# A change to a kernel

A Trainium2 kernel in raw Bass. Each change is traced through the code before it is run; then its result is given, and at the end why.

## The inputs

From the reference program:

~~~python
D_MODEL = 1024
BATCH = 1
SEQ = 256
DEPTH = 1
ROPE_THETA = 10000.0
NORM_EPS = 1e-6
Q_BLOCK = 128
MLA_HEADS = 8
MLA_NOPE_DIM = 64
MLA_ROPE_DIM = 32
MLA_QK_DIM = MLA_NOPE_DIM + MLA_ROPE_DIM
MLA_V_DIM = 64
MLA_Q_LORA = 768
MLA_KV_LORA = 256
MLA_WIDTH = MLA_HEADS * MLA_V_DIM
DIFF_HEADS = 4
DIFF_HEAD_DIM = 64
DIFF_V_DIM = 2 * DIFF_HEAD_DIM
DIFF_WIDTH = DIFF_HEADS * DIFF_V_DIM
N_BRANCHES = 2
IN_WIDTH = MLA_Q_LORA + MLA_KV_LORA + MLA_ROPE_DIM + 3 * DIFF_WIDTH + N_BRANCHES * D_MODEL
N_EXPERTS = 32
TOP_K = 4
D_EXPERT = D_MODEL
SWIGLU_ALPHA = 1.702
SWIGLU_LIMIT = 7.0
kernel_name = 'hybrid_mla_diffattn_gated_moe'
~~~

The reference program's inputs, by name, type and shape:

~~~text
x: float32 [1, 256, 1024]
attn_norm: float32 [1, 1024]
w_in: float32 [1, 1024, 4640]
mla_q_lat_norm: float32 [1, 768]
mla_kv_lat_norm: float32 [1, 256]
mla_w_uq: float32 [1, 768, 768]
mla_w_ukv: float32 [1, 256, 1024]
mla_q_norm: float32 [1, 96]
mla_k_norm: float32 [1, 96]
diff_q_norm: float32 [1, 64]
diff_k_norm: float32 [1, 64]
diff_lambda_q1: float32 [1, 64]
diff_lambda_k1: float32 [1, 64]
diff_lambda_q2: float32 [1, 64]
diff_lambda_k2: float32 [1, 64]
diff_subln: float32 [1, 128]
w_branch_mla: float32 [1, 512, 1024]
w_branch_diff: float32 [1, 512, 1024]
w_out: float32 [1, 1024, 1024]
ffn_norm: float32 [1, 1024]
w_router: float32 [1, 1024, 32]
b_router: float32 [1, 32]
w_mlp1: float32 [1, 32, 1024, 2048]
b_mlp1: float32 [1, 32, 2048]
w_mlp2: float32 [1, 32, 1024, 1024]
b_mlp2: float32 [1, 32, 1024]
~~~

## The kernel

This version passes the check below. Parts that the changes do not touch are left out, as marked.

~~~python
import math
from contextlib import ExitStack
import numpy as np
import concourse.bass as bass
from concourse import mybir
F32 = mybir.dt.float32
F32R = mybir.dt.float32r
I32 = mybir.dt.int32
ALU = mybir.AluOpType
ACT = mybir.ActivationFunctionType
AX = mybir.AxisListType
P = 128
SEQ, D = 256, 1024
NM = SEQ // P
KD = D // P
EPS = 1e-6
HA, NOPE, ROPE_A, VA = 8, 64, 32, 64
QK_A = NOPE + ROPE_A
Q_LORA, KV_LORA = 768, 256
KQ, KKV = Q_LORA // P, KV_LORA // P
HD, DD = 4, 64
SUB, DV = 2 * HD, 2 * DD
WA, WD = HA * VA, HD * DV
LAMBDA_INIT = 0.8 - 0.6 * math.exp(-0.3 * 0)
E, TOP_K, F = 32, 4, D
# ... lines 26 to 35 left out
HALF = 512
# ... lines 37 to 42 left out
ONCE = (3, 6)
# ... lines 44 to 49 left out
FAR = 1024.0
# ... lines 51 to 63 left out
HEAD = head_chunks()
NHEAD = len(HEAD)
# ... lines 66 to 68 left out
def slot_of(n):
    if n - NHEAD in ONCE:
        return WIDE + ONCE.index(n - NHEAD)
    return ring_place(n) % WIDE
def lap_of(n):
    return 1 if n - NHEAD in ONCE else ring_place(n) // WIDE + 1
# ... lines 75 to 81 stand in the diff
            return ctx.enter_context(nc.sbuf_tensor(name, [parts, cols], dt))
        sems = {}
        def sem(name):
            if name not in sems:
                sems[name] = ctx.enter_context(nc.semaphore(name))
            return sems[name]
        with nc.sbuf_tensor("ring_s", [P, RING * SLOT], F32R) as ring_s, \
             nc.sbuf_tensor("feat_s", [P, KD * SEQ], F32R) as feat_s:
            pass
        ring = sb("ring", RING * SLOT)
        feat_r = sb("feat_r", KD * SEQ)
        acc_r = sb("acc_r", NM * D)
        tok_r = sb("tok_r", NM * D)
# ... lines 95 to 101 left out
        qkd_r, soft_r = late_r[:, 0:NM * 2 * WD], late_r[:, NM * 2 * WD:]
        v3 = lambda t, a: t.rearrange("p (a b) -> p a b", a=a)
        acc = v3(acc_r[:], NM)
# ... lines 105 to 112 left out
        dv, va = v3(v_r[:, 0:NM * WD], NM), v_r[:, NM * WD:].rearrange("p (m h d) -> p m h d", m=NM, h=HA)
        latT = v3(latT_r, KQ + KKV)
        o_raw = latT_r.rearrange("p (m h d) -> p m h d", m=NM, h=SUB)
        dqkT = v3(tok_r[:], SUB)
# ... lines 117 to 123 stand in the diff
        b1_sb, b2_sb = qkT_r[0:E, 0:2 * F], qkT_r[0:E, 2 * F:2 * F + D]
        hot_0 = 3 * D
        onehot = qkT_r[:, hot_0:hot_0 + NM * P].rearrange("p (m e s) -> p m e s", m=NM, e=2)
        gated = qkT_r[:, hot_0 + NM * P:hot_0 + 2 * NM * P].rearrange("p (m e s) -> p m e s", m=NM, e=2)
        gatedT = qkT_r[:, hot_0 + 2 * NM * P:hot_0 + 3 * NM * P]
        pick = qkT_r[0:E, hot_0 + 3 * NM * P:hot_0 + 3 * NM * P + P].rearrange("p (e s) -> p e s", e=2)
        xT = v3(feat_r[:, 0:KD * P], KD)
        glu, sig, lin, act_out = (v3(gate_r[:, i * D:(i + 1) * D], 2) for i in range(4))
        aT = [v3(soft_r[:, i * HALF:(i + 1) * HALF], 4) for i in range(2)]
        y_sb = soft_r[:, D:2 * D]
        fold = sb("fold", E)
# ... lines 135 to 141 stand in the diff
        eye32 = sb("eye32", COLS, parts=E)
        place, weight = sb("place", NM * COLS), sb("weight", NM * COLS)
        place_v, weight_v = v3(place[:], NM), v3(weight[:], NM)
        eps = sb("eps", 1)
        ssq = sb("ssq", 64)
        rstd = sb("rstd", 64)
# ... lines 148 to 150 left out
        logit_v = v3(logit[:], NM)
# ... lines 152 to 154 left out
        chosen, expd = sb("chosen", NM * E), sb("expd", NM * E)
        chosen_v, expd_v = v3(chosen[:], NM), v3(expd[:], NM)
        negtop, gsum, grec = sb("negtop", NM), sb("gsum", NM), sb("grec", NM)
# ... lines 158 to 161 left out
        bank = [ctx.enter_context(nc.psum_tensor(f"bank{i}", [P, HALF], F32)) for i in range(8)]
        landed = [sem(f"landed{s}") for s in range(WIDE + len(ONCE))]
        head_landed = [sem(f"head_landed{s}") for s in range(HEAD_RING)]
        ring_used = sem("ring_used")
# ... lines 166 to 184 left out
        def load_expert_chunk(eng, n, c, pair):
            eng.dma_start(slot(n), expert_w[pair, c]).then_inc(landed[slot_of(n)], 16)
        def gain(ap, n):
            return ap.rearrange("(a n) -> a n", a=1).broadcast_to([P, n])
        tab_v = tab.rearrange("p (m c) -> p m c", m=NM)
        def norm_rotate(eng, name, qk, m, n, width, r, gains, rot, tab0, tmp):
# ... lines 191 to 197 left out
            tt = eng.tensor_tensor
            tt(t4, t4, r.unsqueeze(2).broadcast_to([P, 2 * n, width]), ALU.mult).then_inc(sem(f"{name}_normed"), 1)
            eng.wait_ge(sem(f"{name}_normed"), m + 1)
            for i in range(2):
                g = gains[:, i * width:(i + 1) * width].unsqueeze(1).broadcast_to([P, n, width])
                tt(t4[:, i * n:(i + 1) * n], t4[:, i * n:(i + 1) * n], g, ALU.mult).then_inc(sem(f"{name}_scaled"), 1)
            eng.wait_ge(sem(f"{name}_scaled"), 2 * m + 2)
            for dst, x_, by in ((a, x1, cos), (b, x2, sin), (c, x2, cos), (d, x1, sin)):
                tt(dst, x_, by, ALU.mult).then_inc(sem(f"{name}_rotated"), 1)
# ... lines 207 to 211 left out
        def _(sp):
# ... lines 213 to 219 left out
                    sp.dma_start(rows_sb[:], rows).then_inc(sem("small_landed"), 16)
# ... lines 221 to 224 left out
            def load_pair(i, pair, cycle):
                for c in range(JOB_CHUNKS):
# ... lines 227 to 240 left out
                    elif place == 1:
                        sp.wait_ge(sem("qka_turned"), HA)
                        sp.wait_ge(sem("o_turned"), 4)
                    else:
                        sp.wait_ge(ring_used, min(NHEAD - HEAD_RING + 2 * (place - EXTRA + 1), NHEAD))
# ... lines 246 to 251 left out
            for i in range(2 * NM):
                m, c = i % 2, slice((i // 2) * HALF, (i // 2 + 1) * HALF)
                sp.wait_ge(sem("acc_added"), 4 * (PAIRS - 1) + i + 1)
                sp.dma_start(out[m * P:(m + 1) * P, c], acc[:, m, c]).then_inc(sem("stored"), 16)
# ... lines 256 to 258 left out
            with sp.Fori(1, ROUNDS) as r:
                with sp.If(most > r * SLOTS):
# ... lines 261 to 264 left out
                    for m in range(NM):
                        sp.dma_start(out[m * P:(m + 1) * P, :], acc[:, m]).then_inc(sem("stored"), 16)
# ... lines 267 to 269 left out
        def _(pool):
            pool.memset(ident[:], 0.0).then_inc(sem("const_set"), 1)
            pool.memset(before[:], 1.0).then_inc(sem("const_set"), 1)
            pool.memset(ones[:], 1.0).then_inc(sem("const_set"), 1)
            pool.memset(mask[:], 0.0).then_inc(sem("const_set"), 1)
            pool.memset(eye32[:], 0.0).then_inc(sem("const_set"), 1)
            pool.memset(eps[:], EPS).then_inc(sem("const_set"), 1)
            pool.memset(weight[:], 0.0).then_inc(sem("const_set"), 1)
            pool.memset(fold[:], 0.0).then_inc(sem("const_set"), 1)
# ... lines 279 to 281 left out
            for c in (0, 2 * P):
                pool.affine_select(out=mask[:, c:c + P], in_=mask[:, c:c + P], compare_op=ALU.is_ge, fill=-BIG,
                                   base=0, pattern=[[-1, P]], channel_multiplier=1).then_inc(sem("tables_ready"), 1)
            pool.affine_select(out=before[:], in_=before[:], compare_op=ALU.is_gt, fill=0.0, base=0,
                               pattern=[[1, P]], channel_multiplier=-1).then_inc(sem("tables_ready"), 1)
            pool.affine_select(out=eye32[:, 0:ROUNDS * E], in_=eye32[:, 0:ROUNDS * E], compare_op=ALU.not_equal,
                               fill=1.0, base=0, pattern=[[0, ROUNDS], [-1, E]], channel_multiplier=1)\
                .then_inc(sem("tables_ready"), 1)
            for q in range(4):
                pool.affine_select(out=fold[:], in_=fold[:], compare_op=ALU.not_equal, fill=1.0, base=-E * q,
                                   pattern=[[-1, E]], channel_multiplier=1).then_inc(sem("folded"), 1)
                pool.wait_ge(sem("folded"), q + 1)
            pool.iota(iota[:], pattern=[[1, SLOTS]], base=int(FAR), channel_multiplier=0,
                      allow_small_or_imprecise_dtypes=True).then_inc(sem("tables_ready"), 1)
# ... lines 296 to 299 left out
            for m in range(NM):
                r = rstd[:, 40 + HD * m:40 + HD * (m + 1)].unsqueeze(2).broadcast_to([P, HD, DV])
                pool.tensor_tensor(o_b[:, m], o_b[:, m], r, ALU.mult).then_inc(sem("ob_normed"), 1)
            pool.wait_ge(sem("sub_gain_scaled"), 1)
            for m in range(NM):
# ... lines 305 to 310 stand in the diff
                return pe.transpose(dst, src, ident[0:rows, 0:rows])
            def arrive(n):
                pe.wait_ge(head_landed[n % HEAD_RING], 16 * (n // HEAD_RING + 1))
            def split_part(banks, n, ks, ms=range(NM)):
                name, k0, nk, _, cols = HEAD[n]
                i = SPLIT.index(n)
                first = 4 if name == "w_ba" else 0
                kmax = KD if name in ("w_in", "w_out") else 4
                pe.wait_ge(sem("lo_ready"), 2 * i + (2 if ks[-1] == k0 + nk - 1 else 1))
                hi, lo = (v3(v, nk) for v in split_views(i))
                for m in ms:
                    for k in ks:
                        for left, right in ((0, hi), (0, lo), (1, hi)):
                            mm = pe.matmul(banks[m][:, 0:cols], featT[left][:, first + k, m * P:(m + 1) * P], right[:, k - k0, :],
                                           start=(k == 0 and left == 0 and right is hi),
# ... lines 326 to 331 stand in the diff
            pe.wait_ge(sem("ident_ready"), 1)
            for m in range(NM):
                pe.wait_ge(sem("xg_ready"), m + 1)
                for k in range(KD):
                    mm = turn(bank[2 * m + k // 4][:, (k % 4) * P:(k % 4 + 1) * P], xn[:, m, k * P:(k + 1) * P])
# ... lines 337 to 364 left out
            for i in range(KQ // 2):
# ... lines 366 to 372 left out
                mm.then_inc(ring_used, 1)
# ... lines 374 to 382 left out
            mm.then_inc(ring_used, 1)
# ... lines 384 to 438 left out
                mm.then_inc(sem("o_turned"), 1)
# ... lines 440 to 482 left out
            for m in range(NM):
# ... lines 484 to 486 left out
                mm.then_inc(sem("o_turned"), 1)
            split_product((bank[4], bank[5]), (chunk_index("w_bd", 0, HALF),))
            pe.wait_ge(sem("featT_ready"), 8)
            def turn_half(src, h, done, ready):
                for m in range(NM):
                    pe.wait_ge(ready, 2 * h + m + 1)
                    for i in range(4):
                        k = 4 * h + i
                        mm = turn(bank[4 + 2 * h + m][:, i * P:(i + 1) * P], src[:, m, k * P:(k + 1) * P])
                    mm.then_inc(done, 1)
            split_product((bank[0], bank[1]), (chunk_index("w_ba", 0, 0),))
            split_part((bank[2], bank[3]), chunk_index("w_ba", 0, HALF), range(HD), (0,))
            turn_half(merged, 0, sem("merged_turned"), sem("merged_ready"))
            split_part((bank[2], bank[3]), chunk_index("w_ba", 0, HALF), range(HD), (1,))
            n = chunk_index("w_out", 0, 0)
            pe.wait_ge(sem("featT_ready"), 10)
            split_part((bank[0], bank[1]), n, range(KD // 2), (0,))
            turn_half(merged, 1, sem("merged_turned"), sem("merged_ready"))
# ... lines 505 to 542 stand in the diff
                                   skip_group_check=True)
                mm.then_inc(sem("counts"), 1)
                for m in range(NM):
                    mm = turn(bank[2][0:E, SEQ + m * P:SEQ + (m + 1) * P], weight_v[:, m, 0:E])
                mm.then_inc(sem("weights_turned"), 1)
            def gather():
                for k in range(KD):
                    for m in range(NM):
                        mm = pe.matmul(bank[6 + k // 4][:, (k % 4) * P:(k % 4 + 1) * P], t_sb[:, m, k * P:(k + 1) * P],
                                       onehot[:, m].rearrange("p e s -> p (e s)"),
                                       start=(m == 0), stop=(m == 1), skip_group_check=True)
                    if k % 4 == 3:
                        mm.then_inc(sem("gathered"), 1)
# ... lines 556 to 567 left out
            def pair(i, cycle, first=False, second=False):
                j = 2 * cycle + i
                for f in range(2):
                    if not (first and f == 0):
                        if not first:
                            pe.wait_ge(sem("acc_added"), 4 * j - 2 + 2 * f)
                        start_u(f, j)
                    for k in range(KD):
                        if f == 0 and k % 4 == 0:
                            pe.wait_ge(sem("xT_copied"), 2 * j + k // 4 + 1)
# ... lines 578 to 587 stand in the diff
                            pe.wait_ge(sem("act_ready0"), j + 1)
                            turn_act(0)
                for k in range(KD):
                    if k % 4 == 0:
# ... lines 592 to 602 left out
                    if k % 2:
                        mm.then_inc(ring_used, 1)
# ... lines 605 to 613 left out
                    if k == 3:
                        pe.wait_ge(sem("aT_copied1"), j + 1)
                        pe.wait_ge(sem("onehot_ready"), j + 2)
# ... lines 617 to 621 left out
                for h in range(2):
                    pe.wait_ge(sem(f"y_copied{h}"), j + 1)
                    for m in range(NM):
                        if second:
                            pe.matmul(bank[2 * h + m][:], weightT[:, m * P:(m + 1) * P], b2_sb[:, h * HALF:(h + 1) * HALF],
# ... lines 627 to 635 stand in the diff
                pair(0, j)
                pair(1, j)
            most = pe.value_load(fullest_i[0:1, 0:1], min_val=0, max_val=SEQ)
            with pe.Fori(1, ROUNDS) as r:
# ... lines 640 to 644 left out
        def _(act):
            act.dma_start(g_attn, gain(attn_norm, D)).then_inc(sem("gain_landed"), 16)
# ... lines 647 to 652 left out
            def split_hi(i):
                n = SPLIT[i]
                act.wait_ge(head_landed[n % HEAD_RING], 16 * (n // HEAD_RING + 1))
                if i >= BUFFERS:
                    act.wait_ge(ring_used, SPLIT[i - BUFFERS] + 1)
                _, _, nk, _, cols = HEAD[n]
                act.copy(split_views(i)[0], head_slot(n, nk * cols)).then_inc(sem("hi_ready"), 1)
# ... lines 660 to 669 left out
            act.activation(ssq[:, 0:NM], ssq[:, 0:NM], ACT.Sqrt, bias=eps[:], scale=1.0 / D).then_inc(sem("x_rooted"), 1)
# ... lines 671 to 675 left out
            for u, c0 in enumerate((O_Q, O_Q + Q_LORA // 2, O_KV)):
                split_hi(2 * u + 3)
                act.wait_ge(ring_used, chunk_index("w_in", 4, c0) + 1)
# ... lines 679 to 691 left out
            act.activation(ssq[:, 4:6], ssq[:, 4:6], ACT.Sqrt, bias=eps[:], scale=1.0 / Q_LORA).then_inc(sem("lat_rooted"), 1)
            act.activation(ssq[:, 6:8], ssq[:, 6:8], ACT.Sqrt, bias=eps[:], scale=1.0 / KV_LORA).then_inc(sem("lat_rooted"), 1)
            split_hi(9)
            act.wait_ge(ring_used, chunk_index("w_in", 4, O_DQ) + 1)
# ... lines 696 to 737 left out
            for m in range(NM):
                if m:
                    act.wait_ge(sem("qka_summed"), m)
                act.activation(squares, qka[:, m].rearrange("p a b -> p (a b)"), ACT.Square).then_inc(sem("qka_squared"), 1)
            act.wait_ge(sem("qka_summed"), NM)
            for m in range(NM):
                act.activation(rstd[:, 16 * m + 8:16 * m + 24], ssq[:, 16 * m + 8:16 * m + 24], ACT.Sqrt, bias=eps[:],
                               scale=1.0 / QK_A).then_inc(sem("qka_rooted"), 1)
# ... lines 746 to 748 left out
            def oT_copy(i):
                act.wait_ge(sem("o_turned"), i + 1)
                act.wait_ge(ring_used, chunk_index("w_bd", 0, 0))
                k = 4 * (i // 2)
                act.copy(featT[0][:, k:k + 4, (i % 2) * P:(i % 2 + 1) * P], v3(bank[i][:], 4)).then_inc(sem("featT_hi"), 1)
            def exps(s):
# ... lines 755 to 757 left out
                for m in range(NM):
                    c = slice(0, P) if m == 0 else slice(P, 3 * P)
                    act.activation(probs[:, s % 2, c], scored[:, s % 2, c], ACT.Exp, bias=nmax[:, 2 * s + m:2 * s + m + 1],
                                   accum_out=sums[:, 2 * s + m:2 * s + m + 1]).then_inc(sem("exped"), 1)
            def probsT_copy(s):
# ... lines 763 to 765 left out
                act.copy(probsT[:, s % 2], bank[2 + s % 2][:, 0:3 * P]).then_inc(sem("probsT_copied"), 1)
            def gates_copy(s):
                if s % 4 == 3:
                    g = s // 4
                    act.wait_ge(ring_used, chunk_index("w_in", 4, O_GATE + g * HALF) + 1)
                    for m in range(NM):
                        act.activation(gates[:, m, g * HALF:(g + 1) * HALF], bank[6 + m][:], ACT.Copy,
                                       scale=rstd[:, m:m + 1]).then_inc(sem("gates_copied"), 1)
            act.wait_ge(sem("lat_ready"), 4)
            for lo, hi in ((0, SUB), (SUB, SUB + HA)):
                if lo:
                    for p_ in range(0, HA, 2):
                        i = QKA_ORDER[p_]
                        act.wait_ge(sem("qka_turned"), p_ + 1)
                        act.copy(qkaT[0:QK_A, 2 * i:2 * i + 2, :], v3(bank[p_][0:QK_A, :], 2)).then_inc(sem("qkaT_copied0"), 1)
                for s in range(lo, hi + 1):
                    if s < hi:
                        exps(s)
                    if s == 0:
                        act.wait_ge(ring_used, chunk_index("w_in", 4, O_DV) + 1)
# ... lines 786 to 795 left out
                    if s == SUB + 1:
                        for m in range(NM):
                            act.wait_ge(sem("ob_diffed"), m + 1)
                            act.activation(tok_r[:, m * WD:(m + 1) * WD], o_b[:, m].rearrange("p a b -> p (a b)"),
                                           ACT.Square).then_inc(sem("ob_squared"), 1)
                    if s == SUB + 3:
                        act.wait_ge(sem("ob_summed"), NM)
                        act.activation(ssq[:, 40:40 + 2 * HD], ssq[:, 40:40 + 2 * HD], ACT.Sqrt, bias=eps[:],
                                       scale=1.0 / DV).then_inc(sem("ob_rooted"), 1)
            act.wait_ge(sem("scores"), SUB + HA)
# ... lines 806 to 812 stand in the diff
                act.activation(gates[:, m], gates[:, m], ACT.Sigmoid).then_inc(sem("gates_ready"), 1)
            oT_copy(2)
            oT_copy(3)
# ... lines 816 to 824 left out
            load_expert_chunk(act, NHEAD + ONCE[0], ONCE[0], 0)
            split_hi(26)
            split_hi(27)
            def tT_copy(i):
# ... lines 829 to 859 stand in the diff
            def pair(j, first=False):
                for f in range(2):
                    act.wait_ge(sem(f"glu_ready{f}"), j + 1)
                    act.activation(sig[:, f], glu[:, f], ACT.Sigmoid, scale=ALPHA).then_inc(sem(f"sig_ready{f}"), 1)
                    act.wait_ge(sem(f"act_turned{f}"), j + 1)
                    act.wait_ge(ring_used, JOB_CHUNKS * j + NHEAD)
                    act.copy(aT[f], v3(bank[6 + f][:], 4)).then_inc(sem(f"aT_copied{f}"), 1)
                act.wait_ge(sem("gated_turned"), j + 1)
                if not first:
                    act.wait_ge(sem("scattered"), 4 * j)
                else:
                    act.wait_ge(sem("weights_turned"), 1)
# ... lines 872 to 878 stand in the diff
            with act.Fori(1, PAIRS) as j:
                pair(j)
            act.wait_ge(sem("counted"), 1)
            most = act.value_load(fullest_i[0:1, 0:1], min_val=0, max_val=SEQ)
# ... lines 883 to 887 left out
        def _(dve):
            chain = [0]
            def link(ins):
                chain[0] += 1
                ins.then_inc(sem("dve_chain"), 1)
                dve.wait_ge(sem("dve_chain"), chain[0])
            tt, ts, stt = dve.tensor_tensor, dve.tensor_scalar, dve.scalar_tensor_tensor
            dve.memset(logit_v[:, :, E:], -SENTINEL).then_inc(sem("sentinels"), 1)
            dve.wait_ge(sem("gain_landed"), 16)
            for m in range(NM):
                dve.wait_ge(sem(f"x_landed{m}"), 16)
                tt(xn[:, m], acc[:, m], g_attn, ALU.mult).then_inc(sem("xg_ready"), 1)
            def split_lo(i, halves=(0, 1)):
# ... lines 901 to 904 left out
                for a in halves:
                    c = slice(a * nk * cols // 2, (a + 1) * nk * cols // 2)
                    tt(lo[:, c], head_slot(n, nk * cols)[:, c], hi[:, c], ALU.subtract).then_inc(sem("lo_ready"), 1)
            def turned_lo(i, k, m, b, before):
                dve.wait_ge(sem("featT_hi"), before + i + 1)
# ... lines 910 to 916 left out
            for i in range(1, 9):
                if i == 3:
                    dve.wait_ge(sem("x_rooted"), 1)
                    dve.reciprocal(rstd[:, 0:NM], ssq[:, 0:NM]).then_inc(sem("x_inverted"), 1)
                split_lo(i)
            dve.wait_ge(sem("small_landed"), 16)
            link(tt(scratch_m[:, 0:2 * DD], lam_in[:, 0:2 * DD], lam_in[:, 2 * DD:], ALU.mult))
            dve.tensor_reduce(lam[:, 0:2], v3(scratch_m[:, 0:2 * DD], 2), AX.X, ALU.add).then_inc(sem("lambda_summed"), 1)
# ... lines 925 to 927 left out
            for m in range(NM):
                stt(qlat[:, m], qlat[:, m], rstd[:, 4 + m:5 + m], g_qlat, ALU.mult, ALU.mult).then_inc(sem("lat_ready"), 1)
# ... lines 930 to 948 left out
            def scale_mask(s):
# ... lines 950 to 952 left out
                scale = DD ** -0.5 if s < SUB else QK_A ** -0.5
# ... lines 954 to 967 left out
            dve.wait_ge(sem("tables_ready"), TABLES)
            for s in range(SUB + 1):
# ... lines 970 to 977 left out
                if s < NM:
                    dve.wait_ge(sem("qka_rooted"), s + 1)
                    r = rstd[:, 8 + 16 * s:24 + 16 * s]
                    dve.reciprocal(r, r).then_inc(sem("qka_inverted"), 1)
            for p_ in range(1, HA, 2):
                i = QKA_ORDER[p_]
                dve.wait_ge(sem("qka_turned"), p_ + 1)
                dve.tensor_copy(qkaT[0:QK_A, 2 * i:2 * i + 2, :], v3(bank[p_][0:QK_A, :], 2)).then_inc(sem("qkaT_copied1"), 1)
# ... lines 986 to 988 left out
            ts(g_sub, g_sub, 1.0 - LAMBDA_INIT, None, ALU.mult).then_inc(sem("sub_gain_scaled"), 1)
            pairs = o_raw.rearrange("p m (h a) d -> p m h a d", a=2)
            def diff_piece(s):
# ... lines 992 to 997 left out
                elif s == SUB + 2:
                    for m in range(NM):
                        dve.wait_ge(sem("ob_squared"), m + 1)
                        dve.tensor_reduce(ssq[:, 40 + HD * m:40 + HD * (m + 1)], v3(tok_r[:, m * WD:(m + 1) * WD], HD),
                                          AX.X, ALU.add).then_inc(sem("ob_summed"), 1)
                elif s == SUB + 4:
                    dve.wait_ge(sem("ob_rooted"), 1)
                    dve.reciprocal(rstd[:, 40:48], ssq[:, 40:48]).then_inc(sem("ob_inverted"), 1)
# ... lines 1006 to 1016 left out
            def gate(name, h, g0, b0):
                dve.wait_ge(ring_used, chunk_index(name, 0, h * HALF) + 1)
                for m in range(NM):
                    g = gates[:, m, g0 + h * HALF:g0 + (h + 1) * HALF]
                    tt(g, bank[b0 + m][:], g, ALU.mult).then_inc(sem("branch_gated"), 1)
# ... lines 1022 to 1028 left out
            for h in range(2):
                gate("w_ba", h, 0, 2 * h)
                dve.wait_ge(sem("branch_gated"), 6 + 2 * h)
                for m in range(NM):
                    c = slice(h * HALF, (h + 1) * HALF)
                    tt(merged[:, m, c], gates[:, m, c], gates[:, m, D + c.start:D + c.stop], ALU.add)\
                        .then_inc(sem("merged_ready"), 1)
                if h == 1:
                    split_lo(25)
                for m in range(NM):
# ... lines 1039 to 1095 stand in the diff
                link(dve.tensor_reduce(gsum[:, m:m + 1], expd_v[:, m], AX.X, ALU.add))
                link(dve.reciprocal(grec[:, m:m + 1], gsum[:, m:m + 1]))
                ts(weight_v[:, m, 0:E], expd_v[:, m], grec[:, m:m + 1], None, ALU.mult).then_inc(sem("weights_ready"), 1)
            def onehots(j):
                for m in range(NM):
                    ins = tt(onehot[:, m], iota_b, spread(place_v[:, m, bass.ds(2 * j, 2)]), ALU.is_equal)
# ... lines 1102 to 1104 left out
            def pair(j, first=False):
                dve.wait_ge(sem("onehot_ready"), j + 1)
# ... lines 1107 to 1110 left out
                for m in range(NM):
                    ins = tt(gated[:, m], onehot[:, m], spread(weight_v[:, m, bass.ds(2 * j, 2)]), ALU.mult)
                ins.then_inc(sem("gated_ready"), 1)
                dve.wait_ge(sem("gathered"), 2 * j + 2)
                dve.wait_ge(sem("gated_ready"), j + 1)
                onehots(j + 1).then_inc(sem("onehot_ready"), 1)
                for f in range(2):
                    dve.wait_ge(ring_used, JOB_CHUNKS * j + NHEAD + KD // 2 * (f + 1))
                    if not first:
                        dve.wait_ge(sem(f"act_turned{f}"), j)
                    ts(glu[:, f], bank[2 * f][:], LIMIT, None, ALU.min).then_inc(sem(f"glu_ready{f}"), 1)
                    ts(lin[:, f], bank[2 * f + 1][:], LIMIT, -LIMIT, ALU.min, ALU.max).then_inc(sem(f"lin_ready{f}"), 1)
                    dve.wait_ge(sem(f"glu_ready{f}"), j + 1)
                    dve.wait_ge(sem(f"lin_ready{f}"), 2 * j + 1)
                    stt(lin[:, f], lin[:, f], 1.0, glu[:, f], ALU.add, ALU.mult).then_inc(sem(f"lin_ready{f}"), 1)
                    dve.wait_ge(sem(f"lin_ready{f}"), 2 * j + 2)
                    dve.wait_ge(sem(f"sig_ready{f}"), j + 1)
                    tt(act_out[:, f], lin[:, f], sig[:, f], ALU.mult).then_inc(sem(f"act_ready{f}"), 1)
                picks(j + 1).then_inc(sem("pick_ready"), 1)
                if first:
# ... lines 1131 to 1136 stand in the diff
                    h, m = i // 2, i % 2
                    dve.wait_ge(sem("scattered"), 4 * j + i + 1)
                    a = acc[:, m, h * HALF:(h + 1) * HALF]
                    tt(a, bank[i][:], a, ALU.add).then_inc(sem("acc_added"), 1)
            pair(0, first=True)
            dve.memset(place_v[:, :, ROUNDS * E:], 0.0).then_inc(sem("place_pad"), 1)
            for m in range(NM):
                for r in range(1, ROUNDS):
                    ts(place_v[:, m, r * E:(r + 1) * E], place_v[:, m, 0:E], -float(SLOTS * r), None, ALU.add)\
                        .then_inc(sem("placed"), 1)
                    dve.tensor_copy(weight_v[:, m, r * E:(r + 1) * E], weight_v[:, m, 0:E]).then_inc(sem("placed"), 1)
# ... lines 1148 to 1153 left out
            with dve.Fori(1, ROUNDS) as r:
                with dve.If(most > r * SLOTS):
                    dve.wait_ge(sem("stored"), 16 * 2 * NM + 16 * NM * (r - 1))
                    dve.sem_inc(sem("rounds_begun"), 1)
                    with dve.Fori(0, PAIRS) as p_:
                        pair(r * PAIRS + p_)
# ... lines 1160 to 1166 stand in the diff
        inv = (1.0 / (np.float32(10000.0) ** (np.arange(0, dim, 2, dtype=np.float32) / np.float32(dim)))).astype(np.float32)
        ang = np.arange(SEQ, dtype=np.float32)[:, None] * inv[None, :]
        cols += [np.cos(ang).astype(np.float32), np.sin(ang).astype(np.float32)]
    tabs = np.concatenate(cols, axis=1)
    return np.ascontiguousarray(tabs.reshape(NM, P, -1).transpose(1, 0, 2).reshape(P, -1))
# ... lines 1172 to 1177 left out
def expert_weights(w1, w2):
    up = w1.reshape(PAIRS, 2, KD, P, 2, 2, HALF).transpose(0, 5, 2, 3, 1, 4, 6).reshape(PAIRS, 2 * KD, P, SLOT)
    down = w2.reshape(PAIRS, 2, KD, P, D).transpose(0, 2, 3, 1, 4).reshape(PAIRS, KD, P, SLOT)
    chunks = np.concatenate([up, down], axis=1)
    return chunks.reshape(PAIRS, JOB_CHUNKS, 2, P, SLOT).transpose(0, 1, 3, 2, 4).reshape(PAIRS, JOB_CHUNKS, P, DOUBLE)
def row_params(a):
# ... lines 1184 to 1196 stand in the diff
    laid["rows"] = row_params(a)
    arrays = {f"in_{name}": value for name, value in laid.items()}
    args = [nc.dram_tensor(f"in_{name}", value.shape, F32, kind="ExternalInput").ap() for name, value in laid.items()]
    out = nc.dram_tensor("out_h", [SEQ, D], F32, kind="ExternalOutput").ap()
    build(nc, *args, out)
    r = _run(nc, [arrays], core_ids=[0])
    return r.results[0]["out_h"].reshape(1, SEQ, D)
~~~

## The check

Each version is built for the chip and then run in the instruction-level simulator with its race detector on. The run must end, and the outputs must be finite and agree with the reference within bounds. A version can fail by a data race, a semaphore race, a deadlock, NaN or inf, wrong values, a read of memory that it has not written, or a refusal by the build. The simulator fills memory that was never written with NaN and refuses most reads of bytes that still belong to an earlier tile.

## Change 1, to the kernel above

~~~diff
--- before.py
+++ after.py
@@ -75,7 +75,7 @@
 HEAD_AT = [P * sum(nk * cols for _, _, nk, _, cols in HEAD[:n]) for n in range(NHEAD)]
 def chunk_index(matrix, k, c0):
     return next(n for n, (w, k0, nk, c, _) in enumerate(HEAD) if (w, c) == (matrix, c0) and k0 <= k < k0 + nk)
-def build(nc, x, attn_norm, q_lat_norm, kv_lat_norm, ffn_norm, b1, b2, head_w, expert_w, rows, out):
+def build(nc, x, attn_norm, q_lat_norm, kv_lat_norm, b1, b2, head_w, expert_w, rows, out):
     ctx = ExitStack()
     with ctx:
         def sb(name, cols, dt=F32, parts=P):
@@ -117,7 +117,6 @@
         qkaT = v3(qkT_r[:], 2 * HA)
         squares = qkT_r[:, 0:2 * HA * QK_A]
         o_b = qkd_r[:, 0:NM * WD].rearrange("p (m h d) -> p m h d", m=NM, h=HD)
-        g_ffn = soft_r[:, 0:D]
         merged, t_sb, tT = xn, xn, v3(feat_r[:], KD)
         soft = v3(soft_r, 6)
         scored, probs, probsT = soft[:, 0:2], soft[:, 2:4], soft[:, 4:6]
@@ -135,7 +134,7 @@
         partial = sb("partial", SEQ)
         rows_sb = sb("rows_sb", sum(ROW_PARTS))
         cuts = [sum(ROW_PARTS[:i]) for i in range(len(ROW_PARTS) + 1)]
-        tab, g_qkd, g_qka, lam_in, g_sub, b_rt, w_rt = (rows_sb[:, a:b] for a, b in zip(cuts, cuts[1:]))
+        tab, g_qkd, g_qka, lam_in, g_sub, b_rt, w_rt, g_ffn = (rows_sb[:, a:b] for a, b in zip(cuts, cuts[1:]))
         ident, before, ones = sb("ident", P), sb("before", P), sb("ones", P)
         mask = sb("mask", 3 * P)
         iota = sb("iota", SLOTS)
@@ -305,6 +304,9 @@
                 pool.wait_ge(sem("ob_normed"), m + 1)
                 pool.tensor_tensor(o_b[:, m], o_b[:, m], g_sub.unsqueeze(1).broadcast_to([P, HD, DV]), ALU.mult)\
                     .then_inc(sem("ob_ready"), 1)
+            pool.wait_ge(sem("small_landed"), 16)
+            pool.tensor_tensor(v3(w_rt, KD), v3(w_rt, KD), g_ffn.unsqueeze(2).broadcast_to([P, KD, E]), ALU.mult)\
+                .then_inc(sem("router_scaled"), 1)
         @block.tensor
         def _(pe):
             def turn(dst, src, rows=P):
@@ -326,6 +328,8 @@
                                            stop=(k == kmax - 1 and left == 1), skip_group_check=True)
                 if ks[-1] == k0 + nk - 1 and ms[-1] == NM - 1:
                     mm.then_inc(ring_used, 1)
+                elif ks[-1] == kmax - 1 and (name, HEAD[n][3]) == ("w_out", HALF):
+                    mm.then_inc(sem("h_first"), 1)
             def split_product(banks, chunks):
                 for n in chunks:
                     split_part(banks, n, range(HEAD[n][1], HEAD[n][1] + HEAD[n][2]))
@@ -505,38 +509,70 @@
             split_part((bank[0], bank[1]), n, range(KD // 2), (1,))
             pe.wait_ge(sem("featT_ready"), 12)
             split_product((bank[0], bank[1]), (n + 1,))
-            split_product((bank[2], bank[3]), (n + 2, n + 3))
-            def start_u(f, j):
+            wr = v3(w_rt, KD)
+            def h_turn(h, m):
+                pe.wait_ge(sem("h_ready"), 2 * h + m + 1)
+                for i in range(4):
+                    k = 4 * h + i
+                    mm = turn(bank[4 + 2 * h + m][:, i * P:(i + 1) * P], acc[:, m, k * P:(k + 1) * P])
+                mm.then_inc(sem("t_turned"), 1)
+            def part_logits(i, c):
+                for q in range(4):
+                    k = 4 * i + q
+                    mm = pe.matmul(bank[4][q * E:(q + 1) * E, c], wr[:, k, :], tT[:, k, c],
+                                   start=(i == 0), stop=(i == 1), skip_group_check=True)
+                return mm
+            def logits(m):
+                pe.wait_ge(sem("partial_copied"), m + 1)
+                pe.matmul(bank[5][:, m * E:(m + 1) * E], partial[:, m * P:(m + 1) * P], fold[:],
+                          start=True, stop=True, skip_group_check=True).then_inc(sem("logits"), 1)
+            def first_gather(m, ks):
+                for k in ks:
+                    mm = pe.matmul(bank[6 + k // 4][:, (k % 4) * P:(k % 4 + 1) * P], t_sb[:, m, k * P:(k + 1) * P],
+                                   onehot[:, m].rearrange("p e s -> p (e s)"),
+                                   start=(m == 0), stop=(m == 1), skip_group_check=True)
+                    if m == 1 and k % 4 == 3:
+                        mm.then_inc(sem("gathered"), 1)
+            split_part((bank[2], bank[3]), n + 2, range(KD // 2), (0,))
+            split_part((bank[2], bank[3]), n + 3, range(KD // 2, KD), (0,))
+            h_turn(0, 0)
+            h_turn(0, 1)
+            split_part((bank[2], bank[3]), n + 2, range(KD // 2), (1,))
+            h_turn(1, 0)
+            pe.wait_ge(sem("router_scaled"), 1)
+            pe.wait_ge(sem("tT_copied"), 2)
+            part_logits(0, slice(0, SEQ))
+            split_part((bank[2], bank[3]), n + 3, range(KD // 2, KD - 2), (1,))
+            pe.wait_ge(sem("tT_copied"), 3)
+            part_logits(1, slice(0, P)).then_inc(sem("partials"), 1)
+            split_part((bank[2], bank[3]), n + 3, range(KD - 2, KD), (1,))
+            pe.wait_ge(sem("tables_ready"), TABLES)
+            logits(0)
+            h_turn(1, 1)
+            pe.wait_ge(sem("chosen"), 1)
+            pe.matmul(bank[2][:, 0:E], before[:], chosen_v[:, 0], start=True, stop=True, skip_group_check=True)\
+              .then_inc(sem("places"), 1)
+            pe.matmul(bank[2][:, E:2 * E], ones[:], chosen_v[:, 0], start=True, stop=False, skip_group_check=True)
+            pe.wait_ge(sem("tT_copied"), 4)
+            part_logits(1, slice(P, SEQ)).then_inc(sem("partials"), 1)
+            pe.wait_ge(sem("t_scaled"), 1)
+            pe.wait_ge(sem("first_onehot"), 1)
+            first_gather(0, (0, 1))
+            logits(1)
+            first_gather(0, range(2, 6))
+            pe.wait_ge(sem("chosen"), NM)
+            pe.matmul(bank[2][:, E:2 * E], before[:], chosen_v[:, 1], start=False, stop=True, skip_group_check=True)\
+              .then_inc(sem("places"), 1)
+            first_gather(0, range(6, KD))
+            pe.wait_ge(sem("t_scaled"), NM)
+            pe.wait_ge(sem("onehot_ready"), 1)
+            first_gather(1, range(KD))
+            def start_u(f, j, start=True):
                 pe.wait_ge(sem("pick_ready"), j + 1)
                 for g in range(2):
                     c0 = g * F + f * HALF
                     pe.matmul(bank[2 * f + g][:], pick.rearrange("p e s -> p (e s)"), b1_sb[:, c0:c0 + HALF],
-                              start=True, stop=False, skip_group_check=True)
-            for h in range(2):
-                turn_half(t_sb, h, sem("t_turned"), sem("hg_ready"))
-            pe.wait_ge(sem("small_landed"), 16)
-            wr = v3(w_rt, KD)
-            for i in range(2):
-                pe.wait_ge(sem("tT_copied"), 2 * (i + 1))
-                for q in range(4):
-                    k = 4 * i + q
-                    mm = pe.matmul(bank[0][q * E:(q + 1) * E, 0:SEQ], wr[:, k, :], tT[:, k, :],
-                                   start=(i == 0), stop=(i == 1), skip_group_check=True)
-            mm.then_inc(sem("partials"), 1)
-            pe.wait_ge(sem("partial_copied"), 1)
-            pe.wait_ge(sem("tables_ready"), TABLES)
-            for m in range(NM):
-                mm = pe.matmul(bank[1][:, m * E:(m + 1) * E], partial[:, m * P:(m + 1) * P], fold[:],
-                               start=True, stop=True, skip_group_check=True)
-            mm.then_inc(sem("logits"), 1)
-            pe.wait_ge(sem("logits_read"), NM)
-            pe.wait_ge(sem("bias_landed"), 32)
-            start_u(0, 0)
-            pe.wait_ge(sem("chosen"), NM)
-            pe.matmul(bank[2][:, 0:E], before[:], chosen_v[:, 0], start=True, stop=True, skip_group_check=True)
-            pe.matmul(bank[2][:, E:2 * E], ones[:], chosen_v[:, 0], start=True, stop=False, skip_group_check=True)
-            pe.matmul(bank[2][:, E:2 * E], before[:], chosen_v[:, 1], start=False, stop=True, skip_group_check=True)\
-              .then_inc(sem("places"), 1)
+                              start=start, stop=False, skip_group_check=True)
             def weights_turn():
                 for m in range(NM):
                     mm = pe.matmul(bank[3][:, 0:E], ones[:], chosen_v[:, m], start=(m == 0), stop=(m == 1),
@@ -578,10 +614,15 @@
                         if k % 2 == 0:
                             two = pair_arrive(i, cycle, (f * KD + k) // 2)
                         w = two.rearrange("p (k e g n) -> p k e g n", k=2, e=2, g=2)[:, k % 2]
+                        late = first and f == 0
                         for g, b in enumerate((bank[2 * f], bank[2 * f + 1])):
                             for e in range(2):
                                 mm = pe.matmul(b[e * SLOTS:(e + 1) * SLOTS, :], xT[:, k, e * SLOTS:(e + 1) * SLOTS],
-                                               w[:, e, g, :], start=False, stop=(k == KD - 1), skip_group_check=True)
+                                               w[:, e, g, :], start=(late and k == 0), stop=(k == KD - 1),
+                                               skip_group_check=True)
+                        if late and k == 3:
+                            pe.wait_ge(sem("bias_landed"), 32)
+                            start_u(0, j, False)
                         if k % 2:
                             mm.then_inc(ring_used, 1)
                         if f == 1 and k == 5:
@@ -627,9 +668,6 @@
                                       start=True, stop=False, skip_group_check=True)
                         pe.matmul(bank[2 * h + m][:], gatedT[:, m * P:(m + 1) * P], y_sb[:, h * HALF:(h + 1) * HALF],
                                   start=not second, stop=True, skip_group_check=True).then_inc(sem("scattered"), 1)
-            pe.wait_ge(sem("onehot_ready"), 1)
-            pe.wait_ge(sem("t_scaled"), 2)
-            gather()
             pair(0, 0, first=True)
             pair(1, 0, second=True)
             with pe.Fori(1, PAIRS // 2) as j:
@@ -806,7 +844,8 @@
             act.dma_start(b1_sb, b1).then_inc(sem("bias_landed"), 16)
             act.dma_start(b2_sb, b2).then_inc(sem("bias_landed"), 16)
             act.wait_ge(sem("valued"), SUB + HA)
-            act.dma_start(g_ffn, gain(ffn_norm, D)).then_inc(sem("ffn_gain_landed"), 16)
+            act.wait_ge(sem("o_turned"), 2)
+            load_expert_chunk(act, NHEAD + ONCE[1], ONCE[1], 0)
             split_hi(22)
             act.wait_ge(sem("gates_copied"), 8)
             for m in range(NM):
@@ -829,31 +868,34 @@
                 h, m = i // 2, i % 2
                 act.wait_ge(sem("t_turned"), i + 1)
                 act.copy(tT[:, 4 * h:4 * h + 4, m * P:(m + 1) * P], v3(bank[4 + i][:], 4)).then_inc(sem("tT_copied"), 1)
-            for h in range(2):
-                if h:
-                    tT_copy(0)
-                    tT_copy(1)
-                for m in range(NM):
-                    act.wait_ge(sem("h_ready"), 2 * h + m + 1)
-                    if h:
-                        act.wait_ge(sem("h_squared"), m + 1)
-                    act.activation(soft_r[:, D + m * HALF:D + (m + 1) * HALF], acc[:, m, h * HALF:(h + 1) * HALF],
-                                   ACT.Square, accum_out=ssq[:, 50 + 2 * h + m:51 + 2 * h + m]).then_inc(sem("h_squared"), 1)
+            def h_square(h, m):
+                act.wait_ge(sem("h_ready"), 2 * h + m + 1)
+                if (h, m) != (0, 0):
+                    act.wait_ge(sem("h_squared"), 2 * h + m)
+                act.activation(tok_r[:, D:D + HALF], acc[:, m, h * HALF:(h + 1) * HALF],
+                               ACT.Square, accum_out=ssq[:, 50 + 2 * h + m:51 + 2 * h + m]).then_inc(sem("h_squared"), 1)
+            def h_root(m):
+                act.wait_ge(sem("h_squared"), 3 + m)
+                act.wait_ge(sem("h_biased"), 1)
+                act.activation(ssq[:, 54 + m:55 + m], ssq[:, 52 + m:53 + m], ACT.Sqrt, bias=ssq[:, 56 + m:57 + m],
+                               scale=1.0 / D).then_inc(sem("h_rooted"), 1)
+            def t_scale(m):
+                act.wait_ge(sem("h_inverted"), m + 1)
+                if m:
+                    act.wait_ge(sem("h_squared"), 4)
+                act.activation(t_sb[:, m], acc[:, m], ACT.Copy, scale=rstd[:, 54 + m:55 + m]).then_inc(sem("t_scaled"), 1)
+            h_square(0, 0)
+            h_square(0, 1)
+            h_square(1, 0)
+            h_root(0)
+            tT_copy(0)
+            tT_copy(1)
             tT_copy(2)
+            t_scale(0)
+            h_square(1, 1)
             tT_copy(3)
-            act.wait_ge(sem("h_summed"), 1)
-            act.activation(ssq[:, 54:56], ssq[:, 54:56], ACT.Sqrt, bias=eps[:], scale=1.0 / D).then_inc(sem("h_rooted"), 1)
-            act.wait_ge(sem("h_inverted"), 1)
-            for m in range(NM):
-                act.activation(t_sb[:, m], t_sb[:, m], ACT.Copy, scale=rstd[:, 54 + m:55 + m]).then_inc(sem("t_scaled"), 1)
-            act.wait_ge(sem("hg_ready"), 4)
-            act.wait_ge(sem("h_squared"), 4)
-            load_expert_chunk(act, NHEAD + ONCE[1], ONCE[1], 0)
-            def xT_copy(j):
-                for i in range(2):
-                    act.wait_ge(sem("gathered"), 2 * j + i + 1)
-                    act.copy(xT[:, 4 * i:4 * i + 4, :], v3(bank[6 + i][:], 4)).then_inc(sem("xT_copied"), 1)
-            xT_copy(0)
+            h_root(1)
+            t_scale(1)
             for m in range(NM):
                 act.wait_ge(sem("top_negated"), m + 1)
                 act.activation(expd_v[:, m], logit_v[:, m, 0:E], ACT.Exp, bias=negtop[:, m:m + 1]).then_inc(sem("router_exped"), 1)
@@ -872,7 +914,6 @@
                 act.copy(gatedT, bank[2][:, 0:SEQ]).then_inc(sem("gatedT_copied"), 1)
                 if first:
                     act.copy(weightT[:], bank[2][0:E, SEQ:]).then_inc(sem("weightT_copied"), 1)
-                xT_copy(j + 1)
                 act.wait_ge(sem("y_half"), j + 1)
                 act.copy(y_sb[:, 0:HALF], bank[4][:]).then_inc(sem("y_copied0"), 1)
             pair(0, first=True)
@@ -1039,57 +1080,69 @@
                     turned_lo(2 * h + m, 4 * h, m, 4 + 2 * h + m, 8)
             split_lo(26)
             split_lo(27)
-            dve.wait_ge(sem("ffn_gain_landed"), 16)
             dve.wait_ge(sem("merged_turned"), 4)
-            for h in range(2):
-                dve.wait_ge(ring_used, chunk_index("w_out", 4, h * HALF) + 1)
+            def h_add(h, m):
                 c = slice(h * HALF, (h + 1) * HALF)
-                for m in range(NM):
-                    tt(acc[:, m, c], bank[2 * h + m][:], acc[:, m, c], ALU.add).then_inc(sem("h_ready"), 1)
-                for m in range(NM):
-                    dve.wait_ge(sem("h_ready"), 2 * h + m + 1)
-                    tt(t_sb[:, m, c], acc[:, m, c], g_ffn[:, c], ALU.mult).then_inc(sem("hg_ready"), 1)
-            dve.wait_ge(sem("h_squared"), 4)
-            tt(ssq[:, 54:56], ssq[:, 50:52], ssq[:, 52:54], ALU.add).then_inc(sem("h_summed"), 1)
-            dve.wait_ge(sem("partials"), 1)
-            dve.tensor_copy(partial[:], bank[0][:, 0:SEQ]).then_inc(sem("partial_copied"), 1)
-            dve.wait_ge(sem("h_rooted"), 1)
-            dve.reciprocal(rstd[:, 54:56], ssq[:, 54:56]).then_inc(sem("h_inverted"), 1)
-            dve.wait_ge(sem("h_inverted"), 1)
+                tt(acc[:, m, c], bank[2 * h + m][:], acc[:, m, c], ALU.add).then_inc(sem("h_ready"), 1)
+            dve.wait_ge(ring_used, chunk_index("w_out", 4, 0) + 1)
+            h_add(0, 0)
+            h_add(0, 1)
             dve.wait_ge(sem("scores"), SUB + HA)
             dve.tensor_copy(pick, eye32[:, 0:2].unsqueeze(2).broadcast_to([E, 2, SLOTS])).then_inc(sem("pick_ready"), 1)
-            dve.wait_ge(sem("logits"), 1)
-            dve.wait_ge(sem("sentinels"), 1)
+            dve.wait_ge(sem("h_squared"), 2)
+            ts(ssq[:, 56:58], ssq[:, 50:52], 1.0 / D, EPS, ALU.mult, ALU.add).then_inc(sem("h_biased"), 1)
+            dve.wait_ge(sem("h_first"), 1)
+            h_add(1, 0)
+            def h_invert(m):
+                dve.wait_ge(sem("h_rooted"), m + 1)
+                dve.reciprocal(rstd[:, 54 + m:55 + m], ssq[:, 54 + m:55 + m]).then_inc(sem("h_inverted"), 1)
+            def partial_copy(m):
+                dve.wait_ge(sem("partials"), m + 1)
+                dve.tensor_copy(partial[:, m * P:(m + 1) * P], bank[4][:, m * P:(m + 1) * P])\
+                   .then_inc(sem("partial_copied"), 1)
             t8 = [top[:, 8 * m:8 * m + 8] for m in range(NM)]
-            for m in range(NM):
-                stt(logit_v[:, m, 0:E], bank[1][:, m * E:(m + 1) * E], rstd[:, 54 + m:55 + m], b_rt,
+            def choose(m):
+                dve.wait_ge(sem("logits"), m + 1)
+                dve.wait_ge(sem("sentinels"), 1)
+                dve.wait_ge(sem("h_inverted"), m + 1)
+                stt(logit_v[:, m, 0:E], bank[5][:, m * E:(m + 1) * E], rstd[:, 54 + m:55 + m], b_rt,
                     ALU.mult, ALU.add).then_inc(sem("logits_read"), 1)
-            for m in range(NM):
                 dve.wait_ge(sem("logits_read"), m + 1)
                 dve.max(t8[m], logit_v[:, m]).then_inc(sem("topped"), 1)
-            for m in range(NM):
                 dve.wait_ge(sem("topped"), m + 1)
-                ts(negtop[:, m:m + 1], t8[m][:, 0:1], -1.0, None, ALU.mult).then_inc(sem("top_negated"), 1)
-            for m in range(NM):
-                dve.wait_ge(sem("top_negated"), m + 1)
                 dve.memset(t8[m][:, TOP_K:8], -SENTINEL).then_inc(sem("top_cut"), 1)
-            for m in range(NM):
                 dve.wait_ge(sem("top_cut"), m + 1)
                 dve.match_replace(marked_v[:, m], t8[m], logit_v[:, m], SENTINEL).then_inc(sem("matched"), 1)
-            for m in range(NM):
                 dve.wait_ge(sem("matched"), m + 1)
                 ts(chosen_v[:, m], marked_v[:, m, 0:E], SENTINEL, None, ALU.is_ge).then_inc(sem("chosen"), 1)
+                ts(negtop[:, m:m + 1], t8[m][:, 0:1], -1.0, None, ALU.mult).then_inc(sem("top_negated"), 1)
             iota_b = iota[:].unsqueeze(1).broadcast_to([P, 2, SLOTS])
             def spread(ap, parts=P):
                 return ap.unsqueeze(2).broadcast_to([parts, 2, SLOTS])
-            dve.wait_ge(sem("places"), 1)
-            for m in range(NM):
+            def first_onehot(m):
+                dve.wait_ge(sem("places"), m + 1)
+                dve.wait_ge(sem("chosen"), m + 1)
                 stt(place_v[:, m, 0:E], bank[2][:, m * E:(m + 1) * E], FAR, chosen_v[:, m], ALU.add, ALU.mult)\
                     .then_inc(sem("placed"), 1)
-            for m in range(NM):
                 dve.wait_ge(sem("placed"), m + 1)
-                ins = tt(onehot[:, m], iota_b, spread(place_v[:, m, 0:2]), ALU.is_equal)
-            ins.then_inc(sem("onehot_ready"), 1)
+                tt(onehot[:, m], iota_b, spread(place_v[:, m, 0:2]), ALU.is_equal)\
+                    .then_inc(sem("onehot_ready" if m else "first_onehot"), 1)
+            def xT_copy(j):
+                for i in range(2):
+                    dve.wait_ge(sem("gathered"), 2 * j + i + 1)
+                    tt(xT[:, 4 * i:4 * i + 4, :], v3(bank[6 + i][:], 4),
+                       g_ffn[:, 4 * i:4 * i + 4].unsqueeze(2).broadcast_to([P, 4, P]), ALU.mult).then_inc(sem("xT_copied"), 1)
+            h_invert(0)
+            partial_copy(0)
+            dve.wait_ge(ring_used, chunk_index("w_out", 4, HALF) + 1)
+            h_add(1, 1)
+            choose(0)
+            first_onehot(0)
+            partial_copy(1)
+            h_invert(1)
+            choose(1)
+            first_onehot(1)
+            xT_copy(0)
             for m in range(NM):
                 dve.wait_ge(sem("router_exped"), m + 1)
                 link(tt(expd_v[:, m], expd_v[:, m], chosen_v[:, m], ALU.mult))
@@ -1131,6 +1184,7 @@
                     dve.wait_ge(sem("counts"), 1)
                     link(dve.tensor_reduce(fullest[:, 0:1], bank[3][:, 0:E], AX.X, ALU.max))
                     dve.tensor_copy(fullest_i[:], fullest[:, 0:1]).then_inc(sem("counted"), 1)
+                xT_copy(j + 1)
                 dve.wait_ge(ring_used, JOB_CHUNKS * j + NHEAD + JOB_CHUNKS)
                 dve.tensor_copy(y_sb[:, HALF:], bank[5][:]).then_inc(sem("y_copied1"), 1)
                 for i in range(2 * NM):
@@ -1160,7 +1214,7 @@
                     dve.wait_ge(sem("acc_added"), 4 * PAIRS * (r + 1))
                     dve.sem_inc(sem("rounds_added"), 1)
 TABLES = 5
-ROW_PARTS = (NM * (ROPE_A + DD), 2 * DD, 2 * QK_A, 4 * DD, DV, E, KD * E)
+ROW_PARTS = (NM * (ROPE_A + DD), 2 * DD, 2 * QK_A, 4 * DD, DV, E, KD * E, KD)
 def rope_tables():
     cols = []
     for dim in (ROPE_A, DD):
@@ -1184,13 +1238,14 @@
     rows = np.concatenate([a["diff_q_norm"], a["diff_k_norm"], a["mla_q_norm"], a["mla_k_norm"], a["diff_lambda_q1"],
                            a["diff_lambda_q2"], a["diff_lambda_k1"], a["diff_lambda_k2"], a["diff_subln"], a["b_router"]])
     w_rt = a["w_router"].reshape(KD, P, E).transpose(1, 0, 2).reshape(P, KD * E)
-    return np.ascontiguousarray(np.concatenate([rope_tables(), np.broadcast_to(rows, (P, rows.size)), w_rt], axis=1))
+    g_ffn = a["ffn_norm"].reshape(KD, P).T
+    return np.ascontiguousarray(np.concatenate([rope_tables(), np.broadcast_to(rows, (P, rows.size)), w_rt, g_ffn], axis=1))
 def kernel(**inputs):
     import concourse.bacc as _bacc
     from concourse.bass_utils import run_bass_kernel_spmd as _run
     nc = _bacc.Bacc("TRN2", target_bir_lowering=False, num_devices=1, dynamic_dma_scratch_size=1024)
     a = {name: np.ascontiguousarray(value)[0] for name, value in inputs.items()}
-    laid = {name: a[name] for name in ("x", "attn_norm", "mla_q_lat_norm", "mla_kv_lat_norm", "ffn_norm", "b_mlp1", "b_mlp2")}
+    laid = {name: a[name] for name in ("x", "attn_norm", "mla_q_lat_norm", "mla_kv_lat_norm", "b_mlp1", "b_mlp2")}
     laid["head_w"] = head_weights({"w_in": a["w_in"], "w_uq": a["mla_w_uq"], "w_ukv": a["mla_w_ukv"],
                                    "w_bd": a["w_branch_diff"], "w_ba": a["w_branch_mla"], "w_out": a["w_out"]})
     laid["expert_w"] = expert_weights(a["w_mlp1"], a["w_mlp2"])
~~~

### Trace

**Step 1. The diff, hunk by hunk.**
- `build` loses `ffn_norm`. `g_ffn` leaves `soft_r[:, 0:D]` and becomes the last 8 columns of `rows_sb`; `ROW_PARTS` and `row_params` grow by `KD`.
- Pool scales `w_rt` in place and raises `router_scaled`.
- `split_part` can raise `h_first`. The second `w_out` half runs m by m over chunks n+2 and n+3.
- PE transposes `acc` through banks 4 to 7. Partial logits use bank 4, logits bank 5, places bank 2, and `first_gather` banks 6 and 7. `start_u` moves after k=3 of the first pair.
- ACT reorders squares, roots, `tT_copy` and `t_scale`, loads `ONCE[1]` earlier, and loses `xT_copy`.
- DVE runs adds, choice and one-hots per m, and takes over `xT_copy` with `g_ffn`.

**Step 2. The new `g_ffn`.** The unpacking ends `b_rt, w_rt, g_ffn`, and the concatenate ends `w_rt, g_ffn`. `reshape(KD, P).T` puts feature k*128+p at [p, k], the same layout as `w_rt`. Pool's multiply has SBUF operands of shape [128, 8, 32] and waits `small_landed` 16. PE waits `router_scaled` 1 before its first read of `wr`. The logits become rstd * (h @ (g*w)) + b, and `xT` becomes g * gather(h*rstd). The algebra holds.

**Step 3. The split of `w_out`.** Chunk n+2 holds k 0..3 and n+3 holds k 4..7. With ms=(0,), n+3 ends at k=7, so `ms[-1] == NM - 1` is false and the `elif` raises `h_first` once. With ms=(1,), n+2 raises `ring_used`; the n+3 part with k 4,5 ends at 5 and raises nothing; the part with k 6,7 raises `ring_used`. The order n+2, n+3 is kept. `lo_ready` asks 2*i+1 for the first half (k 4,5) and 2*i+2 for the rest. Both split buffers are now held at once; the value of `BUFFERS` is left out, so that point stays open.

**Step 4. Can the three engines deadlock?** DVE adds (0,0) and (0,1), giving `h_ready` 2. ACT squares both, giving `h_squared` 2, and DVE raises `h_biased`. After `h_first`, `h_add(1, 0)` gives `h_ready` 3. ACT squares (1,0), roots m=0, and copies tT 0, 1, 2; PE needs `tT_copied` 2, then 3, and gives `partials` 1. DVE inverts, copies partial 0, and after `ring_used` adds (1,1), giving `h_ready` 4. PE raises `logits` 1 and transposes (1,1), and DVE `choose(0)` raises `chosen` 1. ACT's `t_scale(0)`, `h_square(1, 1)` and `tT_copy(3)` have met their waits, so `tT_copied` 4 arrives. PE gives `partials` 2; `first_onehot` 1 comes from DVE before `partial_copy(1)`. Then `logits` 2, `chosen` 2, `places` 2 and `onehot_ready` 1 follow. No cycle appears.

**Step 5. SBUF scratch and removed waits.** Does `tok_r[:, D:D + HALF]` collide? If `xn` is `tok_r`, it is the first half of `t_sb[:, 1]`. `h_ready` 1 comes after DVE's `merged_turned` 4, so the merged data has been consumed, and `t_scale(1)` waits `h_squared` 4. The `ONCE[1]` load loses its waits on `hg_ready` and `h_squared`, which guarded the old `g_ffn` and square scratch in `soft_r`; both have left `soft_r`. The slot mapping is left out.

**Step 6. Bank 4 and bank 5.** `part_logits(0, ...)` starts four groups at partitions 0, 32, 64 and 96. The Trainium skill's PSUM page says a `first_mm` clears the whole bank on the quadrants it writes, so four quadrants do not disturb each other. The i=1 matmuls add to columns 0:128 and later 128:256, whose bits are set. DVE reads columns 0:128 after `partials` 1, and PE returns to bank 4 only after `logits(0)` waited `partial_copied` 1. `logits(1)` writes bank 5 after `chosen` 1, hence after DVE's read of logits 0. Both banks close.

**Step 7. Bank 2.** The first `before` matmul raises `places` 1, and the next PE instruction writes `bank[2][:, E:2 * E]`. DVE waits `places` 1 and reads `bank[2][:, 0:E]`. What puts that second write before the read? No wait does: `chosen` 1 comes from DVE itself. The bytes are disjoint, but bank and quadrants are the same, and the PSUM page counts that as a collision when the two coincide. Only 32 columns are written, directly behind the increment, so an actual overlap depends on the schedule. This is a possible bank conflict.

**Step 8. Banks 6 and 7: `first_gather`.** The old `gather` closed each k before the next: m=0 with start, then m=1 adding. The new calls are `first_gather(0, (0, 1))`, `(0, range(2, 6))`, `(0, range(6, KD))`, then `first_gather(1, range(KD))`, with `start=(m == 0)`. By hand on bank 6, all 128 partitions:
- m=0, k=0, start: bits of the bank cleared, columns 0:128 written and set.
- m=0, k=1, start: bits of the whole bank cleared, columns 128:256 set. Columns 0:128 keep data but lose their bits.
- m=0, k=2 and k=3, start: the same. After k=3 only columns 384:512 have set bits.
- m=1, k=0, no start: bits of columns 0:128 are clear, so the product overwrites the m=0 sum.
- m=1, k=1 and k=2: overwritten likewise. m=1, k=3: added correctly.

Bank 7 repeats this: k=4, 5, 6 lose the m=0 term and k=7 keeps it.

**Step 9. Does anything restore the lost term?** DVE's `xT_copy(0)` waits `gathered` 1 and 2 and only multiplies the banks by `g_ffn`. A slot holding a token from rows 0..127 has a zero one-hot in m=1, so six of its eight feature blocks become 0. These feed expert pair 0 and are scattered into `acc` with their router weights. Later pairs, if they use the unchanged `gather`, are right. The values are finite, and tokens of the first half routed to experts 0 or 1 are wrong.

**Step 10. The late bias.** With `late`, k=0 starts at partitions 0:64 and 64:128, which are disjoint quadrants. `start_u(0, j, False)` adds after k=3, where all bits are set, and `stop` comes at k=7. This is sound.

**Step 11. Weighing.** The overwrite in `first_gather` happens on every schedule, because PE matmuls land in issue order. The bank 2 overlap is only possible and, if flagged at bank granularity, would be reported earlier. The certain fault ranks first: the run is expected to end with finite outputs that disagree with the reference.

Verdict before the run: it gives wrong values (chance of passing: 5 in 100).

### Result

The version failed with a data race.

~~~text
RaceCondition: Single-core race (core 0)
WRITE(feat_r) without proper synchronization with prior op READ(feat_s) which is PE instruction #930, but this WRITE is only synchronized with PE instructions through #928.
Prior Instruction I-1807 :  PE Matmult out=[dt.float32@bank3_set:[[512, 128], [1, 512]]] in=[dt.float32r@ring_s_set+12288:[[24576, 128], [1, 512]], dt.float32r@feat_s_set+128:[[2048, 128], [1, 128]]] start_tensor_calc=False stop_tensor_calc=False tile_size=(128, 128) tile_position=(0, 0) 
Current Instruction I-3309 : ACT TensorCopy wait:S[t_turned]>=2 out=[dt.float32@feat_r_set+128:[[2048, 128], [256, 4], [1, 128]]] in=[dt.float32@bank5_set:[[512, 128], [1, 512]]]  update:S[tT_copied]++1
~~~

## Trying a fix

ACT's `tT_copy(1)`, waiting `t_turned` 2, writes `feat_r` at +128 (k 0..3, m=1). PE #930 still reads `feat_s`+128 into bank3: `split_part` of chunk n+2 with `(1,)`. The names overlay the same bytes. The change placed `h_turn(0, 1)` before that part, so its increment covers PE only through #928. The copy needs that part's end, which raises `ring_used` for n+2; waiting there keeps PE's order. `tT_copy(0)` and `(2)` follow all m=0 reads, and `(3)` follows every `w_out` read. Two faults found in the trace would remain, so they are mended too: step 8's repeated starts, now one per bank, and step 7's `places`, now raised after the second bank 2 write.

~~~diff
--- before.py
+++ after.py
@@ -531,5 +531,5 @@
                     mm = pe.matmul(bank[6 + k // 4][:, (k % 4) * P:(k % 4 + 1) * P], t_sb[:, m, k * P:(k + 1) * P],
                                    onehot[:, m].rearrange("p e s -> p (e s)"),
-                                   start=(m == 0), stop=(m == 1), skip_group_check=True)
+                                   start=(m == 0 and k % 4 == 0), stop=(m == 1), skip_group_check=True)
                     if m == 1 and k % 4 == 3:
                         mm.then_inc(sem("gathered"), 1)
@@ -551,7 +551,7 @@
             h_turn(1, 1)
             pe.wait_ge(sem("chosen"), 1)
-            pe.matmul(bank[2][:, 0:E], before[:], chosen_v[:, 0], start=True, stop=True, skip_group_check=True)\
+            pe.matmul(bank[2][:, 0:E], before[:], chosen_v[:, 0], start=True, stop=True, skip_group_check=True)
+            pe.matmul(bank[2][:, E:2 * E], ones[:], chosen_v[:, 0], start=True, stop=False, skip_group_check=True)\
               .then_inc(sem("places"), 1)
-            pe.matmul(bank[2][:, E:2 * E], ones[:], chosen_v[:, 0], start=True, stop=False, skip_group_check=True)
             pe.wait_ge(sem("tT_copied"), 4)
             part_logits(1, slice(P, SEQ)).then_inc(sem("partials"), 1)
@@ -890,4 +890,5 @@
             h_root(0)
             tT_copy(0)
+            act.wait_ge(ring_used, chunk_index("w_out", 0, HALF) + 1)
             tT_copy(1)
             tT_copy(2)
~~~

The new wait puts `tT_copy(1)` after the last m=1 read of k 0..3. PE reaches that increment without `tT_copied`, so no cycle arises. One start per bank leaves later columns' bits clear for m=0 to overwrite and m=1 to add; `places` still totals 2. The remaining risk is a hidden fault around left-out lines, above all the slot of the earlier `ONCE[1]` load or a scratch overlap. A pass is likelier than not. Chance of passing: 72 in 100.

The patched version passed the check.

The run bears out the `tT_copy(1)` wait; the patched version was not run on a chip. It cures the fault and gives up that copy's overlap with the m=1 pass over n+2. The try says "Two faults found in the trace", but step 7 calls bank 2 only "a possible bank conflict". No run tested the start flags or the moved `places` alone, so no run shows that either is needed. The printed code allocates `ring_s` and `feat_s`, releases them at `pass`, and then allocates `ring` and `feat_r` with the same sizes, and the message pairs `feat_s` with `feat_r`; only the lines that define `featT` are left out, and the message shows the matmul reading `feat_s`.

## Why change 1 failed

A semaphore raised by a PE matmul or transpose vouches for the reads PE issued before it, not for those issued after it. Before the change, both m of n+2 and n+3 preceded the first turn of `t_sb`, so `t_turned` implied all of them. The Trainium skill's overview says engines run in parallel and unsynced access to one memory is a real hazard. On a chip, `w_out` products could read transposed h; no run shows how often.

The trace in hindsight. No step compared the bytes of `tT` with those of `featT`. Step 4 walked past the place, "copies tT 0, 1, 2", checking that semaphores arrive but not what each copy overwrites. Step 3 recorded the new m-by-m order without asking who writes the left operand `featT[left][:, first + k, m * P:(m + 1) * P]` meanwhile. The printed `merged, t_sb, tT = xn, xn, v3(feat_r[:], KD)`, the `feat_s`/`feat_r` pair, and `h_turn(0, 1)` before the m=1 pass pointed to it, though the lines that define `featT` are left out. Step 11 therefore ranked a later wrong value first.

Steps 8 and 9 follow from the PSUM page's zero region, but the first run stopped before showing them, and no run had the repeated starts without the race. The patched version starts only at `k % 4 == 0`, so it lacks that fault. Step 7's possible bank 2 conflict is absent there too: `places` 1 now comes from the second write, so DVE's read follows both.

To carry over. When a matmul pass is split and another engine's copy is released by an increment between the parts, list the operand bytes the later parts still read and check that the copy's wait covers them, through aliased tensor names too.
